# A change to a kernel

A Trainium2 kernel in Tile. Each change is traced through the code before it is run; then its result is given, and at the end why.

## The inputs

From the reference program:

~~~python
D_MODEL = 1024
BATCH = 1
SEQ = 2048
DEPTH = 1
HEAD_DIM = 64
CONV_WIDTH = D_MODEL // 2
CONV_GROUPS = CONV_WIDTH // HEAD_DIM
CONV_K = 3
LRU_WIDTH = D_MODEL
LRU_HEADS = LRU_WIDTH // HEAD_DIM
LRU_CONV_K = 4
LRU_C = 8.0
MIX_WIDTH = CONV_WIDTH + LRU_WIDTH
IN_COLS = 3 * CONV_WIDTH + 2 * LRU_WIDTH
D_FF = 4 * D_MODEL
EPS = 1e-6
kernel_name = "hymba_style_shortconv_rglru_block"
_drawn_inputs = setup_inputs
def setup_inputs(seed: int = 0) -> dict:
    key = jax.random.key(seed)
    ks = jax.random.split(key, 20)
    L = DEPTH
    nrm = jax.random.normal
    x = nrm(ks[0], (BATCH, SEQ, D_MODEL), jnp.float32)
    norm_mix_g = 1.0 + 0.02 * nrm(ks[1], (L, D_MODEL), jnp.float32)
    w_in = nrm(ks[2], (L, D_MODEL, IN_COLS), jnp.float32) * D_MODEL ** -0.5
    conv_w = nrm(ks[3], (L, CONV_K, CONV_WIDTH), jnp.float32) * CONV_K ** -0.5
    rnn_conv_w = nrm(ks[4], (L, LRU_CONV_K, LRU_WIDTH), jnp.float32) * LRU_CONV_K ** -0.5
    rnn_conv_b = 0.01 * nrm(ks[5], (L, LRU_WIDTH), jnp.float32)
    w_a = nrm(ks[6], (L, LRU_HEADS, HEAD_DIM, HEAD_DIM), jnp.float32) * HEAD_DIM ** -0.5
    b_a = 0.01 * nrm(ks[7], (L, LRU_WIDTH), jnp.float32)
    w_x = nrm(ks[8], (L, LRU_HEADS, HEAD_DIM, HEAD_DIM), jnp.float32) * HEAD_DIM ** -0.5
    b_x = 0.01 * nrm(ks[9], (L, LRU_WIDTH), jnp.float32)
    a_c = jax.random.uniform(ks[10], (L, LRU_WIDTH), jnp.float32, 0.9, 0.999)
    s = a_c ** (1.0 / LRU_C)
    lru_lambda = jnp.log(s) - jnp.log1p(-s)
    g_norm_conv = 1.0 + 0.02 * nrm(ks[11], (L, CONV_WIDTH), jnp.float32)
    g_norm_rnn = 1.0 + 0.02 * nrm(ks[12], (L, LRU_WIDTH), jnp.float32)
    w_out = nrm(ks[13], (L, MIX_WIDTH, D_MODEL), jnp.float32) * MIX_WIDTH ** -0.5
    norm_mlp_g = 1.0 + 0.02 * nrm(ks[14], (L, D_MODEL), jnp.float32)
    w_mlp_in = nrm(ks[15], (L, D_MODEL, D_FF), jnp.float32) * D_MODEL ** -0.5
    w_mlp_out = nrm(ks[16], (L, D_FF, D_MODEL), jnp.float32) * D_FF ** -0.5
    final_norm_g = 1.0 + 0.02 * nrm(ks[17], (D_MODEL,), jnp.float32)
    return {"x": x, "norm_mix_g": norm_mix_g, "w_in": w_in, "conv_w": conv_w,
            "rnn_conv_w": rnn_conv_w, "rnn_conv_b": rnn_conv_b,
            "w_a": w_a, "b_a": b_a, "w_x": w_x, "b_x": b_x,
            "lru_lambda": lru_lambda, "g_norm_conv": g_norm_conv,
            "g_norm_rnn": g_norm_rnn, "w_out": w_out, "norm_mlp_g": norm_mlp_g,
            "w_mlp_in": w_mlp_in, "w_mlp_out": w_mlp_out,
            "final_norm_g": final_norm_g}
def setup_inputs(seed=0):
    import zlib
    import numpy as np
    out = dict(_drawn_inputs(seed))
    spreads = {}
    factors = {'b_a': 28.086,
     'b_x': 21.869,
     'g_norm_conv': 82.129,
     'g_norm_rnn': 62.939,
     'norm_mlp_g': 13.776,
     'final_norm_g': 23.358}
    for name, (base, spread) in spreads.items():
        noise = np.random.default_rng([zlib.crc32(name.encode()), seed]).standard_normal(out[name].shape)
        drawn = base * np.exp(spread * noise) if base else spread * noise
        out[name] = __import__('jax').numpy.asarray(drawn.astype(out[name].dtype))
    for name, factor in factors.items():
        out[name] = (out[name] * factor).astype(out[name].dtype)
    return out
~~~

## The kernel

This version passes the check below.

~~~python
from contextlib import ExitStack
import concourse.bass as bass
import concourse.tile as tile
from concourse import mybir
from concourse._compat import with_exitstack
from concourse.masks import make_identity
F32 = mybir.dt.float32
F32R = mybir.dt.float32r
AF = mybir.ActivationFunctionType
ALU = mybir.AluOpType
MUL, ADD, SUB, MAX = ALU.mult, ALU.add, ALU.subtract, ALU.max
P = 128
SEQ = 2048
D = 1024
KD = D // P
TB = 512
NB = SEQ // TB
NT = TB // P
NLRU = 8
NCONV = 4
COL_B, COL_C, COL_V, COL_X, COL_G = 0, 512, 1024, 1536, 2560
DFF = 4096
NS = DFF // 512
EPS = 1e-6
SLOTS = 42
WSLOTS = 14
AHEAD = 2
OUT_AHEAD = 2
LEAD = 6
XLOAD = 13
XNORM = 14
ZPOOL = True
ROWS = [
    ("conv_w", 12),
    ("rnn_conv_w", 32),
    ("rnn_conv_b", 8),
    ("b_a", 8),
    ("b_x", 8),
    ("lru_lambda", 8),
    ("g_norm_conv", 4),
    ("g_norm_rnn", 8),
]
@with_exitstack
def block_kernel(
    ctx: ExitStack,
    tc: tile.TileContext,
    x,
    norm_mix_g,
    w_in,
    conv_w,
    rnn_conv_w,
    rnn_conv_b,
    w_a,
    b_a,
    w_x,
    b_x,
    lru_lambda,
    g_norm_conv,
    g_norm_rnn,
    w_out,
    norm_mlp_g,
    w_mlp_in,
    w_mlp_out,
    final_norm_g,
    out,
):
    nc = tc.nc
    V = nc.vector
    x = x[0]
    w_in = w_in[0]
    w_out = w_out[0]
    w1 = w_mlp_in[0]
    w2 = w_mlp_out[0]
    outf = out[0]
    cp = ctx.enter_context(tc.tile_pool(name="cp", bufs=1))
    hp = ctx.enter_context(tc.tile_pool(name="hp", bufs=2))
    tp = ctx.enter_context(tc.tile_pool(name="tp", bufs=SLOTS - WSLOTS))
    wp = ctx.enter_context(tc.tile_pool(name="wp", bufs=WSLOTS))
    sp = ctx.enter_context(tc.tile_pool(name="sp", bufs=4))
    psp = ctx.enter_context(
        tc.tile_pool(name="psp", bufs=4, space=bass.MemoryType.PSUM)
    )
    def temp(name, shape=(P, 2, TB), dt=F32):
        return tp.tile(list(shape), dt, tag="t", name=name)
    def wtile(name, shape, dt=F32):
        return wp.tile(list(shape), dt, tag="w", name=name)
    def psum(name, shape=(P, 2, TB)):
        return psp.tile(list(shape), F32, tag="ps", name=name)
    def small(name):
        return sp.tile([P, NT], F32, tag=name, name=name)
    def src_col(w, col):
        v = w[:, col : col + 256].rearrange("(k p) c -> p k c", p=P)
        return [v[:, 0:4, :], v[:, 4:8, :]], (P, 4, 256)
    def src_row(w, row):
        v = w[row : row + 256, :].rearrange("(j p) n -> p j n", p=P)
        return [v[:, 0:1, :], v[:, 1:2, :]], (P, 1, D)
    def src_quad(w, row):
        v = w[row : row + 512, :].rearrange("(h j p) n -> p h j n", p=P, j=2)
        return [
            v[:, i, :, 512 * c : 512 * c + 512] for i in range(2) for c in range(2)
        ], (P, 2, 512)
    units = []
    for b in range(NB):
        for pr in range(4):
            units.append(("x%d" % pr, src_col(w_in, COL_X + 256 * pr)))
            units.append(("g%d" % pr, src_col(w_in, COL_G + 256 * pr)))
        for pr in range(2):
            for nm, col in (("c", COL_C), ("v", COL_V), ("b", COL_B)):
                units.append((nm + str(pr), src_col(w_in, col + 256 * pr)))
        for pr in range(4):
            units.append(("oB%d" % pr, src_row(w_out, 512 + 256 * pr)))
        for pr in range(2):
            units.append(("oA%d" % pr, src_row(w_out, 256 * pr)))
        for g in range(2 * NS):
            units.append(("m%d" % g, src_col(w1, 256 * g)))
        for j in range(2):
            units.append(("r%d" % j, src_row(w2, DFF - 512 + 256 * j)))
    raws = {}
    splits = {}
    cursor = [0]
    def load_tiles(srcs, shape, name, new):
        tiles = []
        for s in srcs:
            r = new(name, shape)
            nc.sync.dma_start(r, s)
            tiles.append(r)
        return tiles
    def split_into(hi, lo, src, lo_engine=None):
        nc.scalar.copy(hi, src)
        (lo_engine or V).tensor_tensor(lo, src, hi.bitcast(F32), SUB)
    def load_unit(u):
        if u < len(units) and u not in raws and u not in splits:
            raws[u] = load_tiles(*units[u][1], "raw", wtile)
    def split_unit(u, lo_engine=None):
        if u >= len(units) or u in splits:
            return
        load_unit(u)
        shape = units[u][1][1]
        his, los = [], []
        for r in raws.pop(u):
            hi = wtile("w_hi", shape, F32R)
            lo = wtile("w_lo", shape, F32R)
            split_into(hi, lo, r, lo_engine)
            his.append(hi)
            los.append(lo)
        splits[u] = (his, los)
    def take(nm, ahead=AHEAD, lo_engine=None):
        u = cursor[0]
        assert units[u][0] == nm, (units[u][0], nm)
        cursor[0] += 1
        for v in range(u + 1, u + ahead + 1):
            load_unit(v)
        if ahead:
            load_unit(u + ahead + 1)
        for v in range(u + 1, u + ahead + 1):
            split_unit(v, lo_engine)
        return splits.pop(u)
    def passes(s, m):
        return [(s[0], m[0]), (s[0], m[1]), (s[1], m[0])]
    def mm_cols(ps, w, h, j, lo=0, hi=TB, ks=range(KD)):
        for k in ks:
            pl = passes(w, h)
            for i, (ws, hs) in enumerate(pl):
                nc.tensor.matmul(
                    ps[:, j, lo:hi],
                    ws[k // 4][:, k % 4, j * P : (j + 1) * P],
                    hs[:, k, lo:hi],
                    start=k == 0 and i == 0,
                    stop=k == KD - 1 and i == len(pl) - 1,
                )
    def col_unit(nm, h, ahead=AHEAD):
        w = take(nm, ahead)
        ps = psum("ps_" + nm[0])
        for ks in (range(4), range(4, KD)):
            for j in range(2):
                mm_cols(ps, w, h, j, ks=ks)
        return ps
    def mm_rows(ps, y, w, j, t, first, final):
        pl = passes(y, w)
        for i, (ys, ws) in enumerate(pl):
            for half in range(2):
                nc.tensor.matmul(
                    ps[:, half, :],
                    ys[:, j, t * P : (t + 1) * P],
                    ws[j][:, 0, half * 512 : (half + 1) * 512],
                    start=first and i == 0,
                    stop=final and i == len(pl) - 1,
                )
    ident = cp.tile([P, P], F32, name="ident")
    make_identity(nc, ident)
    ones = cp.tile([P, 1], F32, name="ones")
    nc.gpsimd.memset(ones, 1.0)
    xt = {}
    def load_x(b, ths=(0, 1)):
        for th in ths:
            for dh in range(2):
                r = temp("x")
                r0 = b * TB + th * 256
                nc.sync.dma_start(
                    r,
                    x[r0 : r0 + 256, dh * 512 : dh * 512 + 512].rearrange(
                        "(t p) d -> p t d", p=P
                    ),
                )
                xt[b, th, dh] = r
    def x_half(b, t, dh):
        return xt[b, t // 2, dh][:, t % 2, :]
    def gain(src):
        g = temp("gain", (P, D))
        nc.sync.dma_start(g, src[None, :].broadcast_to([P, D]))
        return g
    def load_gates():
        res = []
        for src in (w_a, w_x):
            r = temp("gate_raw", (P, NLRU, P))
            nc.gpsimd.memset(r, 0.0)
            sv = src[0].rearrange("(c e) i j -> e i c j", e=2)
            for e in range(2):
                nc.sync.dma_start(
                    r[64 * e : 64 * e + 64, :, 64 * e : 64 * e + 64], sv[e]
                )
            hi = temp("gate_hi", (P, NLRU, P), F32R)
            lo = temp("gate_lo", (P, NLRU, P), F32R)
            split_into(hi, lo, r, nc.gpsimd)
            res.append((hi, lo))
        return res
    load_x(0, (0,))
    gmix = gain(norm_mix_g[0])
    load_unit(0)
    load_x(0, (1,))
    load_unit(1)
    warm = cp.tile([P, 1], F32, name="warm")
    nc.scalar.activation(warm, ones, AF.Sqrt)
    nrows = sum(n for _, n in ROWS)
    prow = temp("prow", (P, P))
    srcs = dict(
        conv_w=conv_w[0].rearrange("k (c q) -> (k c) q", q=P),
        rnn_conv_w=rnn_conv_w[0].rearrange("k (c q) -> (k c) q", q=P),
        rnn_conv_b=rnn_conv_b.rearrange("o (c q) -> (o c) q", q=P),
        b_a=b_a.rearrange("o (c q) -> (o c) q", q=P),
        b_x=b_x.rearrange("o (c q) -> (o c) q", q=P),
        lru_lambda=lru_lambda.rearrange("o (c q) -> (o c) q", q=P),
        g_norm_conv=g_norm_conv.rearrange("o (c q) -> (o c) q", q=P),
        g_norm_rnn=g_norm_rnn.rearrange("o (c q) -> (o c) q", q=P),
    )
    off = {}
    o = 0
    for nm, n in ROWS:
        nc.sync.dma_start(prow[o : o + n, :], srcs[nm])
        off[nm] = o
        o += n
    def rstd_of(dst, v, n):
        a = small("rs_a")[:, :n]
        s = small("rs_s")[:, :n]
        q = small("rs_q")[:, :n]
        V.tensor_scalar(a, v, 1.0 / D, EPS, MUL, ADD)
        root = nc.scalar.activation(s, a, AF.Sqrt)
        V.reciprocal(s, s)
        if n == 1:
            V.scalar_tensor_tensor(q, s, a, s, MUL, MUL)
        else:
            V.tensor_mul(q, s, s)
            V.tensor_mul(q, q, a)
        V.tensor_scalar(q, q, -0.5, 1.5, MUL, ADD)
        V.tensor_mul(dst, s, q)
        return root.ins
    junk = [cp.tile([P, TB], F32, name="junk")] * 2
    HALF = [slice(0, 512), slice(512, D)]
    def norm_tile(b, t, g, spread=False):
        ss = small("ss")
        rs = small("rs")[:, 0:1]
        if spread:
            sq = junk
            xs = [x_half(b, t, i) for i in range(2)]
        else:
            xs = temp("xs")
            xs = [xs[:, i, :] for i in range(2)]
            sq = xs
        for i in range(2):
            nc.scalar.activation(
                sq[i], x_half(b, t, i), AF.Square, accum_out=ss[:, i : i + 1]
            )
        V.tensor_add(ss[:, 0:1], ss[:, 0:1], ss[:, 1:2])
        root = rstd_of(rs, ss[:, 0:1], 1)
        if spread:
            for i, sl in enumerate(HALF):
                nc.scalar.activation(xs[i], xs[i], AF.Copy, scale=rs)
                nc.gpsimd.tensor_tensor(xs[i], xs[i], g[:, sl], MUL)
            return xs, root
        for i, sl in enumerate(HALF):
            V.scalar_tensor_tensor(xs[i], x_half(b, t, i), rs, g[:, sl], MUL, MUL)
        return xs, root
    def new_h():
        return (
            hp.tile([P, KD, TB], F32R, tag="h", name="h_hi"),
            hp.tile([P, KD, TB], F32R, tag="h", name="h_lo"),
        )
    def to_h(xs, h, t, parts=1):
        ps = psum("tps", (P, KD, P))
        for k in range(KD):
            nc.tensor.transpose(ps[:, k, :], xs[k // 4][:, k % 4 * P : (k % 4 + 1) * P], ident)
        sl = slice(t * P, (t + 1) * P)
        w = KD // parts
        for i in range(parts):
            ks = slice(i * w, (i + 1) * w)
            hi = nc.scalar.copy(h[0][:, ks, sl], ps[:, ks, :])
            lo = V.tensor_sub(h[1][:, ks, sl], ps[:, ks, :], h[0][:, ks, sl].bitcast(F32))
        return hi.ins, lo.ins
    start_x = psum("start_x")
    with tc.manual_schedule(
        engines={nc.scalar.engine, nc.vector.engine, nc.tensor.engine}
    ):
        h = new_h()
        x01 = [norm_tile(0, t, gmix)[0] for t in range(2)]
        for t in range(2):
            to_h(x01[t], h, t)
        split_unit(0)
        w = take("x0", ahead=0)
        for j in range(2):
            mm_cols(start_x, w, h, j, 0, 256)
        x23 = [norm_tile(0, t, gmix)[0] for t in range(2, NT)]
        for t in range(2, NT):
            to_h(x23[t - 2], h, t)
        for j in range(2):
            mm_cols(start_x, w, h, j, 256, TB)
        split_unit(1)
    gates = load_gates()
    split_unit(2, nc.gpsimd)
    prm = cp.tile([P, nrows], F32, name="prm")
    pps = psum("pps", (P, P))
    nc.tensor.transpose(pps[:, :nrows], prow[:nrows, :], ident[:nrows, :nrows])
    V.tensor_copy(prm, pps[:, :nrows])
    def par(nm, i):
        return prm[:, off[nm] + i : off[nm] + i + 1]
    lam = prm[:, off["lru_lambda"] : off["lru_lambda"] + 8]
    L8 = [P, NLRU]
    l_neg = cp.tile(L8, F32, name="l_neg")
    l_abs = cp.tile(L8, F32, name="l_abs")
    l_u = cp.tile(L8, F32, name="l_u")
    l_d = cp.tile(L8, F32, name="l_d")
    l_w = cp.tile(L8, F32, name="l_w")
    l_w2 = cp.tile(L8, F32, name="l_w2")
    l_s = cp.tile(L8, F32, name="l_s")
    sp4 = cp.tile(L8, F32, name="sp4")
    sp8 = cp.tile(L8, F32, name="sp8")
    V.tensor_scalar(l_neg, lam, -1.0, 0.0, MUL, MAX)
    V.scalar_tensor_tensor(l_abs, l_neg, 2.0, lam, MUL, ADD)
    nc.scalar.activation(l_u, l_abs, AF.Exp, scale=-1.0)
    V.tensor_scalar(l_d, l_u, 2.0, None, ADD)
    V.reciprocal(l_d, l_d)
    V.tensor_mul(l_w, l_u, l_d)
    V.tensor_mul(l_w2, l_w, l_w)
    V.tensor_scalar(l_s, l_w2, 2.0 / 15, 2.0 / 13, MUL, ADD)
    for n in (11, 9, 7, 5, 3, 1):
        V.tensor_mul(l_s, l_s, l_w2)
        V.tensor_scalar(l_s, l_s, 2.0 / n, None, ADD)
    V.tensor_mul(l_s, l_s, l_w)
    V.tensor_add(l_s, l_s, l_neg)
    V.tensor_scalar(sp4, l_s, -4.0, None, MUL)
    V.tensor_scalar(sp8, l_s, -8.0, None, MUL)
    halo = cp.tile([P, NLRU, 3], F32, name="halo")
    haloc = cp.tile([P, NCONV, 2], F32, name="haloc")
    state = cp.tile([P, NLRU, 1], F32, name="state")
    nc.gpsimd.memset(halo, 0.0)
    nc.gpsimd.memset(haloc, 0.0)
    nc.gpsimd.memset(state, 0.0)
    def split_y(y, nm, c0):
        hi = temp("y_hi", dt=F32R)
        lo = temp("y_lo", dt=F32R)
        for j in range(2):
            g = par(nm, c0 + j)
            nc.scalar.activation(hi[:, j, :], y[:, j, :], AF.Copy, scale=g)
            V.scalar_tensor_tensor(
                lo[:, j, :], y[:, j, :], g, hi[:, j, :].bitcast(F32), MUL, SUB
            )
        return (hi, lo)
    def add_sq(acc, y, q):
        nc.gpsimd.tensor_tensor(q, y, y, MUL)
        if acc is None:
            return q
        nc.gpsimd.tensor_tensor(acc, acc, q, ADD)
        return acc
    def stats(acc, n, nm):
        nc.gpsimd.tensor_tensor(acc[:, 0, :], acc[:, 0, :], acc[:, 1, :], ADD)
        ps = psum("sps", (P, NT))
        for t in range(NT):
            nc.tensor.matmul(
                ps[:, t : t + 1],
                acc[:, 0, t * P : (t + 1) * P],
                ones,
                start=True,
                stop=True,
            )
        ss = small("ys_" + nm)
        V.tensor_scalar(ss, ps, float(D) / n, None, MUL)
        r = small("yr_" + nm)
        rstd_of(r, ss, NT)
        return r
    def lru_conv(pr, h, first=False):
        c0 = 2 * pr
        psx = start_x if first else col_unit("x%d" % pr, h)
        xr_in = temp("xr_in", (P, 2, TB + 3))
        nc.scalar.copy(xr_in[:, :, 0:3], halo[:, c0 : c0 + 2, :])
        nc.scalar.copy(xr_in[:, :, 3:], psx)
        nc.gpsimd.tensor_copy(halo[:, c0 : c0 + 2, :], xr_in[:, :, TB : TB + 3])
        xr = temp("xr")
        for j in range(2):
            c = c0 + j
            V.tensor_scalar(
                xr[:, j, :],
                xr_in[:, j, 0:TB],
                par("rnn_conv_w", c),
                par("rnn_conv_b", c),
                MUL,
                ADD,
            )
            for k in range(1, 4):
                V.scalar_tensor_tensor(
                    xr[:, j, :],
                    xr_in[:, j, k : k + TB],
                    par("rnn_conv_w", 8 * k + c),
                    xr[:, j, :],
                    MUL,
                    ADD,
                )
        xr_hl = (temp("xr_hi", dt=F32R), temp("xr_lo", dt=F32R))
        split_into(*xr_hl, xr)
        return xr, xr_hl
    def lru_gelu(pr, h):
        psg = col_unit("g%d" % pr, h)
        g = temp("g")
        s = temp("s")
        nc.scalar.copy(g, psg)
        nc.scalar.activation(s, psg, AF.Square)
        V.tensor_scalar(s, s, 0.044715, 1.0, MUL, ADD)
        V.tensor_mul(s, s, g)
        return g, s
    def lru_scan(pr, xrs, gs, acc):
        c0 = 2 * pr
        xr, xr_hl = xrs
        g, s = gs
        r = temp("r")
        gi = temp("gi")
        for j in range(2):
            c = c0 + j
            pr_ = psum("psri")
            for half, wg in enumerate(gates):
                pl = passes(wg, xr_hl)
                for i, (ws, xsrc) in enumerate(pl):
                    nc.tensor.matmul(
                        pr_[:, half, :],
                        ws[:, c, :],
                        xsrc[:, j, :],
                        start=i == 0,
                        stop=i == len(pl) - 1,
                    )
            nc.scalar.activation(r[:, j, :], pr_[:, 0, :], AF.Sigmoid, bias=par("b_a", c))
            nc.scalar.activation(gi[:, j, :], pr_[:, 1, :], AF.Sigmoid, bias=par("b_x", c))
        nc.gpsimd.tensor_tensor(gi, gi, xr, MUL)
        v = temp("v")
        for j in range(2):
            c = c0 + j
            nc.scalar.activation(v[:, j, :], r[:, j, :], AF.Tanh, scale=sp4[:, c : c + 1])
        nc.scalar.activation(s, s, AF.Tanh, scale=0.7978845608028654)
        for j in range(2):
            c = c0 + j
            nc.scalar.activation(r[:, j, :], r[:, j, :], AF.Exp, scale=sp8[:, c : c + 1])
        V.scalar_tensor_tensor(v, r, 1.0, v, ADD, MUL)
        V.tensor_scalar(r, v, 1.0, None, ADD)
        V.scalar_tensor_tensor(v, v, 2.0, v, ADD, MUL)
        nc.scalar.activation(v, v, AF.Sqrt, scale=-1.0)
        V.tensor_mul(gi, gi, v)
        for j in range(2):
            c = c0 + j
            V.tensor_tensor_scan(
                v[:, j, :], r[:, j, :], gi[:, j, :], state[:, c, :], MUL, ADD
            )
        nc.gpsimd.tensor_copy(state[:, c0 : c0 + 2, :], v[:, :, TB - 1 : TB])
        V.scalar_tensor_tensor(s, s, 1.0, g, ADD, MUL)
        V.scalar_tensor_tensor(s, v, 0.5, s, MUL, MUL)
        return s, add_sq(acc, s, v)
    def conv_c(pr, h):
        psc = col_unit("c%d" % pr, h)
        gc = temp("gc")
        nc.scalar.copy(gc, psc)
        return gc
    def conv_v(pr, h, gc):
        c0 = 2 * pr
        psv = col_unit("v%d" % pr, h)
        cv = temp("cv", (P, 2, TB + 2))
        nc.scalar.copy(cv[:, :, 0:2], haloc[:, c0 : c0 + 2, :])
        V.tensor_mul(cv[:, :, 2:], psv, gc)
        nc.gpsimd.tensor_copy(haloc[:, c0 : c0 + 2, :], cv[:, :, TB : TB + 2])
        u = temp("u")
        for j in range(2):
            c = c0 + j
            V.tensor_scalar(u[:, j, :], cv[:, j, 0:TB], par("conv_w", c), None, MUL)
            for k in range(1, 3):
                V.scalar_tensor_tensor(
                    u[:, j, :],
                    cv[:, j, k : k + TB],
                    par("conv_w", 4 * k + c),
                    u[:, j, :],
                    MUL,
                    ADD,
                )
        return u, cv[:, :, 0:TB]
    def conv_b(pr, h, acc, uq):
        u, q = uq
        psb = col_unit("b%d" % pr, h)
        V.tensor_mul(u, psb, u)
        return u, add_sq(acc, u, q)
    class Quad:
        ORDER = (1, 7, 2, 5, 6, 3, 4)
        def __init__(self, sg):
            self.sg = sg
            self.zz = [None, None]
            self.ready = {}
        def load(self):
            raw = load_tiles(*src_quad(w2, 512 * self.sg), "w2", temp)
            self.b11, self.b12, self.b21, self.b22 = raw
        def lhs(self, i):
            za, zb = self.zz
            a11, a21 = za[:, :, 0:256], za[:, :, 256:512]
            if zb is not None:
                a12, a22 = zb[:, :, 0:256], zb[:, :, 256:512]
            tt = nc.gpsimd.tensor_tensor
            if i == 1:
                return a11
            if i == 2:
                return a12
            if i == 4:
                return a22
            if i == 7:
                self.s = temp("s23", (P, 2, 2, 256))
                tt(self.s[:, 0], a11, a21, SUB)
                return self.s[:, 0]
            if i == 5:
                tt(a21, a21, a22, ADD)
                return a21
            if i == 6:
                tt(self.s[:, 1], a21, a11, SUB)
                return self.s[:, 1]
            if i == 3:
                tt(a12, a12, self.s[:, 1], SUB)
                return a12
        def rhs(self, i):
            tt = nc.gpsimd.tensor_tensor
            if i == 1:
                return self.b11
            if i == 2:
                return self.b21
            if i == 3:
                return self.b22
            if i == 7:
                t3 = temp("t3")
                tt(t3, self.b22, self.b12, SUB)
                return t3
            if i == 5:
                tt(self.b12, self.b12, self.b11, SUB)
                return self.b12
            if i == 6:
                self.t2 = temp("t2")
                tt(self.t2, self.b22, self.b12, SUB)
                return self.t2
            if i == 4:
                tt(self.b21, self.b21, self.t2, SUB)
                return self.b21
        def prepare(self, i):
            z = temp("z_hl", (P, 2, 2, 256), F32R)
            split_into(z[:, 0], z[:, 1], self.lhs(i), nc.gpsimd if ZPOOL else V)
            hi = temp("w_hi", dt=F32R)
            lo = temp("w_lo", dt=F32R)
            split_into(hi, lo, self.rhs(i))
            self.ready[i] = ((z[:, 0], z[:, 1]), (hi, lo))
        def multiply(self, i, acc):
            z, w = self.ready.pop(i)
            ps = psum("pso")
            pl = passes(z, w)
            for t in range(2):
                for p in range(2):
                    for n, (zs, ws) in enumerate(pl):
                        nc.tensor.matmul(
                            ps[:, t, :],
                            zs[:, p, t * P : (t + 1) * P],
                            ws[:, p, :],
                            start=p == 0 and n == 0,
                            stop=p == 1 and n == len(pl) - 1,
                        )
            if i in (1, 5, 6, 7) and self.sg == 0:
                nc.scalar.copy(acc[i], ps)
            else:
                V.tensor_add(acc[i], ps, acc[i])
    def split_plain(zz):
        hi = temp("z_hi", dt=F32R)
        lo = temp("z_lo", dt=F32R)
        split_into(hi, lo, zz)
        return hi, lo
    def multiply_plain(zs, ws, b, t):
        ps = psum("pso")
        for f in range(2):
            for j in range(2):
                mm_rows(ps, zs[f], ws[f], j, t, f == 0 and j == 0, f == 1 and j == 1)
        for dh in range(2):
            xv = x_half(b, t, dh)
            V.tensor_add(xv, ps[:, dh], xv)
    def finish(b):
        gfin = gain(final_norm_g)
        q = nc.gpsimd if b + 1 < NB else nc.sync
        for t in range(NT):
            ss = small("ss")
            rs = small("rs")[:, 0:1]
            for i in range(2):
                nc.scalar.activation(
                    junk[i], x_half(b, t, i), AF.Square, accum_out=ss[:, i : i + 1]
                )
            V.tensor_add(ss[:, 0:1], ss[:, 0:1], ss[:, 1:2])
            rstd_of(rs, ss[:, 0:1], 1)
            r0 = b * TB + t * P
            for i, sl in enumerate(HALF):
                xv = x_half(b, t, i)
                V.scalar_tensor_tensor(xv, xv, rs, gfin[:, sl], MUL, MUL)
                q.dma_start(outf[r0 : r0 + P, sl], xv)
    for b in range(NB):
        accA = accB = None
        ysB, ysA = [None] * 4, [None] * 2
        xr = lru_conv(0, h, b == 0)
        for pr in range(4):
            gs = lru_gelu(pr, h)
            nxt = lru_conv(pr + 1, h) if pr < 3 else conv_c(0, h)
            ysB[pr], accB = lru_scan(pr, xr, gs, accB)
            xr = nxt
        load_x(b)
        u = conv_v(0, h, xr)
        ysA[0], accA = conv_b(0, h, accA, u)
        gc = conv_c(1, h)
        u = conv_v(1, h, gc)
        rB = stats(accB, D, "B")
        ysA[1], accA = conv_b(1, h, accA, u)
        po = [psum("po") for _ in range(NT)]
        for pr in range(4):
            w = take("oB%d" % pr, ahead=OUT_AHEAD)
            y = split_y(ysB[pr], "g_norm_rnn", 2 * pr)
            for t in range(NT):
                for j in range(2):
                    mm_rows(po[t], y, w, j, t, pr == 0 and j == 0, pr == 3 and j == 1)
        for t in range(NT):
            for dh in range(2):
                xv = x_half(b, t, dh)
                V.scalar_tensor_tensor(xv, po[t][:, dh], rB[:, t : t + 1], xv, MUL, ADD)
        rA = stats(accA, 512, "A")
        gmlp = gain(norm_mlp_g[0])
        po = [psum("po") for _ in range(NT)]
        ws = [take("oA0", ahead=2, lo_engine=nc.gpsimd), take("oA1", ahead=0)]
        ys = [split_y(ysA[pr], "g_norm_conv", 2 * pr) for pr in range(2)]
        h2 = new_h()
        xs = None
        for t in range(NT):
            for pr in range(2):
                for j in range(2):
                    mm_rows(po[t], ys[pr], ws[pr], j, t, pr == 0 and j == 0, pr == 1 and j == 1)
            for dh in range(2):
                xv = x_half(b, t, dh)
                V.scalar_tensor_tensor(xv, po[t][:, dh], rA[:, t : t + 1], xv, MUL, ADD)
            prev = xs
            xs, root = norm_tile(b, t, gmlp)
            if t:
                with tc.issue_after(root):
                    to_h(prev, h2, t - 1)
        quads = [Quad(sg) for sg in range(NS)]
        def square(g, ps):
            zz = temp("zz")
            nc.scalar.activation(zz, ps, AF.Relu)
            nc.scalar.activation(zz, zz, AF.Square)
            quads[g // 2].zz[g % 2] = zz
        quads[0].load()
        w = take("m0", ahead=0)
        ps = psum("psz")
        mm_cols(ps, w, h2, 0, 0, 256)
        mm_cols(ps, w, h2, 1, 0, 256, range(4))
        last_act, last_dve = to_h(xs, h2, NT - 1, 2)
        mm_cols(ps, w, h2, 1, 0, 256, range(4, KD))
        for j in range(2):
            mm_cols(ps, w, h2, j, 256, TB)
        c = cursor[0]
        with tc.issue_after(last_act), tc.issue_after(last_dve):
            split_unit(c)
            load_unit(c + 1)
        square(0, ps)
        acc = {1: temp("acc1"), 5: temp("acc5"), 6: temp("acc6"), 7: temp("acc7")}
        acc[2] = xt[b, 0, 0]
        acc[3] = xt[b, 0, 1]
        acc[4] = xt[b, 1, 0]
        seq = [("m", 1)]
        for sg in range(NS - 1):
            seq += [("m", 2 * sg + 2)] + [("p", sg, i) for i in Quad.ORDER[:4]]
            seq += [("m", 2 * sg + 3)] + [("p", sg, i) for i in Quad.ORDER[4:]]
        seq += [("t", t) for t in range(NT)]
        prods = [n for n, it in enumerate(seq) if it[0] == "p"]
        more = b + 1 < NB
        done = 0
        for n, it in enumerate(seq):
            while done < len(prods) and prods[done] <= n + LEAD:
                _, sg, i = seq[prods[done]]
                za, zb = quads[sg].zz
                if za is None or (zb is None and i not in (1, 7)):
                    break
                quads[sg].prepare(i)
                done += 1
                if i == 6 and sg + 2 < NS:
                    quads[sg + 1].load()
            if it[0] == "m":
                g = it[1]
                ps = col_unit("m%d" % g, h2, ahead=0)
                square(g, ps)
                c = cursor[0]
                split_unit(c)
                load_unit(c + 1)
                if more and g == XLOAD:
                    gmix = gain(norm_mix_g[0])
                    load_x(b + 1)
                if more and g == XNORM:
                    xsn = [norm_tile(b + 1, t, gmix, spread=True)[0] for t in range(NT)]
            elif it[0] == "p":
                _, sg, i = it
                quads[sg].multiply(i, acc)
                if sg == NS - 2:
                    if i == 6:
                        split_unit(cursor[0] + 1)
                        load_unit(cursor[0] + 2)
                        zl = [split_plain(zz) for zz in quads[NS - 1].zz]
                        if more:
                            h = new_h()
                            to_h(xsn[0], h, 0)
                    if i == 3 and more:
                        to_h(xsn[1], h, 1)
                    if i == 4:
                        if more:
                            to_h(xsn[2], h, 2)
                        x11, x12 = xt[b, 0, 0], xt[b, 0, 1]
                        x21, x22 = xt[b, 1, 0], xt[b, 1, 1]
                        for dst, src in (
                            (x11, acc[1]),
                            (acc[6], acc[1]),
                            (acc[5], acc[6]),
                            (x12, acc[5]),
                            (x22, acc[5]),
                            (x22, acc[7]),
                            (acc[7], acc[6]),
                            (x21, acc[7]),
                        ):
                            nc.gpsimd.tensor_tensor(dst, dst, src, ADD)
            else:
                t = it[1]
                if t == 0:
                    wl = [take("r%d" % j, ahead=0) for j in range(2)]
                multiply_plain(zl, wl, b, t)
                if more and t == 0:
                    to_h(xsn[3], h, 3)
                    split_unit(cursor[0])
                    load_unit(cursor[0] + 1)
                if more and t == 2:
                    split_unit(cursor[0] + 1)
                    gates = load_gates()
        if more:
            finish(b)
    finish(NB - 1)
_INS = ["x", "norm_mix_g", "w_in", "conv_w", "rnn_conv_w", "rnn_conv_b", "w_a", "b_a",
        "w_x", "b_x", "lru_lambda", "g_norm_conv", "g_norm_rnn", "w_out", "norm_mlp_g",
        "w_mlp_in", "w_mlp_out", "final_norm_g"]
_OUTS = [((1, 2048, 1024), "float32")]
def kernel(**inputs):
    import numpy as _np
    import concourse.bacc as _bacc
    import concourse.tile as _tile
    from concourse import mybir as _mybir
    from concourse.bass_utils import run_bass_kernel_spmd as _run
    nc = _bacc.Bacc("TRN2", target_bir_lowering=False, num_devices=1)
    arrays, args = {}, []
    for name in _INS:
        a = _np.ascontiguousarray(inputs[name])
        arrays[f"in_{name}_dram"] = a
        args.append(nc.dram_tensor(f"in_{name}_dram", a.shape, _mybir.dt.from_np(a.dtype), kind="ExternalInput").ap())
    for i, (shape, dtype) in enumerate(_OUTS):
        dt = _mybir.dt.from_np(_np.dtype(dtype))
        args.append(nc.dram_tensor(f"out_{i}_dram", shape, dt, kind="ExternalOutput").ap())
    with _tile.TileContext(nc) as tc:
        block_kernel(tc, *args)
    r = _run(nc, [arrays], core_ids=[0])
    return r.results[0]["out_0_dram"]
~~~

## The check

Each version is built for the chip and then run in the instruction-level simulator with its race detector on. The run must end, and the outputs must be finite and agree with the reference within bounds. A version can fail by a data race, a semaphore race, a deadlock, NaN or inf, wrong values, a read of memory that it has not written, or a refusal by the build. The simulator fills memory that was never written with NaN and refuses most reads of bytes that still belong to an earlier tile. Tile gives a tile its slot at its first write; tiles of one tag take their slots in the order in which the code first writes them, while other ready work may be reordered; a deadlock over slots is found when the kernel is built.

## Change 1, to the kernel above

~~~diff
--- before.py
+++ after.py
@@ -62,6 +62,7 @@
     w_mlp_in,
     w_mlp_out,
     final_norm_g,
+    x_t,
     out,
 ):
     nc = tc.nc
@@ -188,9 +189,10 @@
                 )
     ident = cp.tile([P, P], F32, name="ident")
     make_identity(nc, ident)
-    ones = cp.tile([P, 1], F32, name="ones")
+    ones = cp.tile([P, P], F32, name="ones")
     nc.gpsimd.memset(ones, 1.0)
     xt = {}
+    xtt = {}
     def load_x(b, ths=(0, 1)):
         for th in ths:
             for dh in range(2):
@@ -203,6 +205,18 @@
                     ),
                 )
                 xt[b, th, dh] = r
+    def load_xt(b, ths=None):
+        for q in range(2 if ths else 4):
+            r = temp("xT", (P, 4, 256) if ths else (P, 2, TB))
+            if ths:
+                th = ths[0]
+                c0 = b * TB + th * 256
+                src = x_t[q * 512 : q * 512 + 512, c0 : c0 + 256]
+                xtt[b, q, th] = r
+            else:
+                src = x_t[q * 256 : q * 256 + 256, b * TB : b * TB + TB]
+                xtt[b, q] = r
+            nc.sync.dma_start(r, src.rearrange("(k p) s -> p k s", p=P))
     def x_half(b, t, dh):
         return xt[b, t // 2, dh][:, t % 2, :]
     def gain(src):
@@ -224,13 +238,16 @@
             split_into(hi, lo, r, nc.gpsimd)
             res.append((hi, lo))
         return res
+    g_row = temp("g_row", (KD, P))
     load_x(0, (0,))
-    gmix = gain(norm_mix_g[0])
+    nc.sync.dma_start(g_row, norm_mix_g[0].rearrange("(k p) -> k p", p=P))
+    load_xt(0, (0,))
     load_unit(0)
     load_x(0, (1,))
+    load_xt(0, (1,))
     load_unit(1)
     warm = cp.tile([P, 1], F32, name="warm")
-    nc.scalar.activation(warm, ones, AF.Sqrt)
+    nc.scalar.activation(warm, ones[:, 0:1], AF.Sqrt)
     nrows = sum(n for _, n in ROWS)
     prow = temp("prow", (P, P))
     srcs = dict(
@@ -264,32 +281,41 @@
         V.tensor_scalar(q, q, -0.5, 1.5, MUL, ADD)
         V.tensor_mul(dst, s, q)
         return root.ins
-    junk = [cp.tile([P, TB], F32, name="junk")] * 2
+    junk = cp.tile([P, TB], F32, name="junk")
     HALF = [slice(0, 512), slice(512, D)]
-    def norm_tile(b, t, g, spread=False):
+    def norm_tile(b, t, g):
         ss = small("ss")
         rs = small("rs")[:, 0:1]
-        if spread:
-            sq = junk
-            xs = [x_half(b, t, i) for i in range(2)]
-        else:
-            xs = temp("xs")
-            xs = [xs[:, i, :] for i in range(2)]
-            sq = xs
+        xs = temp("xs")
         for i in range(2):
             nc.scalar.activation(
-                sq[i], x_half(b, t, i), AF.Square, accum_out=ss[:, i : i + 1]
+                xs[:, i, :], x_half(b, t, i), AF.Square, accum_out=ss[:, i : i + 1]
             )
         V.tensor_add(ss[:, 0:1], ss[:, 0:1], ss[:, 1:2])
         root = rstd_of(rs, ss[:, 0:1], 1)
-        if spread:
-            for i, sl in enumerate(HALF):
-                nc.scalar.activation(xs[i], xs[i], AF.Copy, scale=rs)
-                nc.gpsimd.tensor_tensor(xs[i], xs[i], g[:, sl], MUL)
-            return xs, root
         for i, sl in enumerate(HALF):
-            V.scalar_tensor_tensor(xs[i], x_half(b, t, i), rs, g[:, sl], MUL, MUL)
+            V.scalar_tensor_tensor(xs[:, i, :], x_half(b, t, i), rs, g[:, sl], MUL, MUL)
         return xs, root
+    def norm_rows(b, ts):
+        n = len(ts)
+        s2 = [small("s2_%d" % i)[:, :n] for i in range(2)]
+        rs = small("rs_x")[:, :n]
+        for i in range(2):
+            for k, t in enumerate(ts):
+                nc.scalar.activation(
+                    junk, x_half(b, t, i), AF.Square, accum_out=s2[i][:, k : k + 1]
+                )
+        V.tensor_add(s2[0], s2[0], s2[1])
+        rstd_of(rs, s2[0], n)
+        diag = temp("diag", (P, n, P))
+        for k in range(n):
+            V.tensor_scalar(diag[:, k, :], ident, rs[:, k : k + 1], None, MUL)
+        ps = psum("bc", (P, n * P))
+        nc.tensor.matmul(ps, ones, diag.rearrange("p n q -> p (n q)"), start=True, stop=True)
+        return ps
+    def scale_rows(r, k0, ps, n):
+        for k in range(n):
+            V.scalar_tensor_tensor(r[:, k, :], r[:, k, :], gmix[:, k0 + k : k0 + k + 1], ps, MUL, MUL)
     def new_h():
         return (
             hp.tile([P, KD, TB], F32R, tag="h", name="h_hi"),
@@ -298,7 +324,7 @@
     def to_h(xs, h, t, parts=1):
         ps = psum("tps", (P, KD, P))
         for k in range(KD):
-            nc.tensor.transpose(ps[:, k, :], xs[k // 4][:, k % 4 * P : (k % 4 + 1) * P], ident)
+            nc.tensor.transpose(ps[:, k, :], xs[:, k // 4, k % 4 * P : (k % 4 + 1) * P], ident)
         sl = slice(t * P, (t + 1) * P)
         w = KD // parts
         for i in range(parts):
@@ -306,23 +332,28 @@
             hi = nc.scalar.copy(h[0][:, ks, sl], ps[:, ks, :])
             lo = V.tensor_sub(h[1][:, ks, sl], ps[:, ks, :], h[0][:, ks, sl].bitcast(F32))
         return hi.ins, lo.ins
+    gmix = cp.tile([P, KD], F32, name="gmix")
     start_x = psum("start_x")
     with tc.manual_schedule(
         engines={nc.scalar.engine, nc.vector.engine, nc.tensor.engine}
     ):
         h = new_h()
-        x01 = [norm_tile(0, t, gmix)[0] for t in range(2)]
-        for t in range(2):
-            to_h(x01[t], h, t)
-        split_unit(0)
-        w = take("x0", ahead=0)
-        for j in range(2):
-            mm_cols(start_x, w, h, j, 0, 256)
-        x23 = [norm_tile(0, t, gmix)[0] for t in range(2, NT)]
-        for t in range(2, NT):
-            to_h(x23[t - 2], h, t)
-        for j in range(2):
-            mm_cols(start_x, w, h, j, 256, TB)
+        gps = psum("gps", (P, KD))
+        nc.tensor.transpose(gps, g_row, ident[:KD, :KD])
+        V.tensor_copy(gmix, gps)
+        for th in range(2):
+            sl = slice(256 * th, 256 * th + 256)
+            bc = norm_rows(0, (2 * th, 2 * th + 1))
+            for q in range(2):
+                r = xtt[0, q, th]
+                ks = slice(4 * q, 4 * q + 4)
+                scale_rows(r, 4 * q, bc, 4)
+                split_into(h[0][:, ks, sl], h[1][:, ks, sl], r)
+            if th == 0:
+                split_unit(0)
+                w = take("x0", ahead=0)
+            for j in range(2):
+                mm_cols(start_x, w, h, j, 256 * th, 256 * th + 256)
         split_unit(1)
     gates = load_gates()
     split_unit(2, nc.gpsimd)
@@ -387,7 +418,7 @@
             nc.tensor.matmul(
                 ps[:, t : t + 1],
                 acc[:, 0, t * P : (t + 1) * P],
-                ones,
+                ones[:, 0:1],
                 start=True,
                 stop=True,
             )
@@ -612,7 +643,7 @@
             rs = small("rs")[:, 0:1]
             for i in range(2):
                 nc.scalar.activation(
-                    junk[i], x_half(b, t, i), AF.Square, accum_out=ss[:, i : i + 1]
+                    junk, x_half(b, t, i), AF.Square, accum_out=ss[:, i : i + 1]
                 )
             V.tensor_add(ss[:, 0:1], ss[:, 0:1], ss[:, 1:2])
             rstd_of(rs, ss[:, 0:1], 1)
@@ -698,6 +729,9 @@
         seq += [("t", t) for t in range(NT)]
         prods = [n for n, it in enumerate(seq) if it[0] == "p"]
         more = b + 1 < NB
+        def x_to_h(q):
+            ks = slice(2 * q, 2 * q + 2)
+            split_into(h[0][:, ks], h[1][:, ks], xtt[b + 1, q])
         done = 0
         for n, it in enumerate(seq):
             while done < len(prods) and prods[done] <= n + LEAD:
@@ -717,10 +751,12 @@
                 split_unit(c)
                 load_unit(c + 1)
                 if more and g == XLOAD:
-                    gmix = gain(norm_mix_g[0])
                     load_x(b + 1)
+                    load_xt(b + 1)
                 if more and g == XNORM:
-                    xsn = [norm_tile(b + 1, t, gmix, spread=True)[0] for t in range(NT)]
+                    bc = norm_rows(b + 1, range(NT))
+                    for q in range(4):
+                        scale_rows(xtt[b + 1, q], 2 * q, bc, 2)
             elif it[0] == "p":
                 _, sg, i = it
                 quads[sg].multiply(i, acc)
@@ -731,12 +767,12 @@
                         zl = [split_plain(zz) for zz in quads[NS - 1].zz]
                         if more:
                             h = new_h()
-                            to_h(xsn[0], h, 0)
+                            x_to_h(0)
                     if i == 3 and more:
-                        to_h(xsn[1], h, 1)
+                        x_to_h(1)
                     if i == 4:
                         if more:
-                            to_h(xsn[2], h, 2)
+                            x_to_h(2)
                         x11, x12 = xt[b, 0, 0], xt[b, 0, 1]
                         x21, x22 = xt[b, 1, 0], xt[b, 1, 1]
                         for dst, src in (
@@ -756,7 +792,7 @@
                     wl = [take("r%d" % j, ahead=0) for j in range(2)]
                 multiply_plain(zl, wl, b, t)
                 if more and t == 0:
-                    to_h(xsn[3], h, 3)
+                    x_to_h(3)
                     split_unit(cursor[0])
                     load_unit(cursor[0] + 1)
                 if more and t == 2:
@@ -777,8 +813,9 @@
     from concourse.bass_utils import run_bass_kernel_spmd as _run
     nc = _bacc.Bacc("TRN2", target_bir_lowering=False, num_devices=1)
     arrays, args = {}, []
-    for name in _INS:
-        a = _np.ascontiguousarray(inputs[name])
+    for name in _INS + ["x_t"]:
+        a = inputs["x"][0].T if name == "x_t" else inputs[name]
+        a = _np.ascontiguousarray(a)
         arrays[f"in_{name}_dram"] = a
         args.append(nc.dram_tensor(f"in_{name}_dram", a.shape, _mybir.dt.from_np(a.dtype), kind="ExternalInput").ap())
     for i, (shape, dtype) in enumerate(_OUTS):
~~~

### Trace

1. The hunks in order.
- Signature: new DRAM argument `x_t` before `out`.
- `ones` grows from [128,1] to [128,128] in `cp`; new dict `xtt`.
- `load_xt`: new tiles of tag "t", (P,4,256) or (P,2,512), DMA from `x_t` on the sync queue.
- Start: `g_row` (8,128) of tag "t" replaces `gain(norm_mix_g[0])`; two `load_xt(0, ...)` calls; `warm` reads `ones[:, 0:1]`.
- `junk` becomes one tile; `norm_tile` loses `spread` and returns a 3-D `xs`; new `norm_rows` (small tags `s2_0`, `s2_1`, `rs_x`, "t" tile `diag`, PSUM `bc` of tag "ps") and `scale_rows`.
- `to_h` indexes `xs[:, k // 4, ...]`.
- Manual block: `gmix` [128,8] in `cp`, PSUM `gps`, a loop over `th` filling `h` from `xtt`.
- `stats` uses `ones[:, 0:1]`; `finish` uses `junk`.
- MLP loop: `x_to_h`, `load_xt(b + 1)` at g=13, `norm_rows`/`scale_rows` at g=14; four `to_h` calls replaced.
- Host: `x_t = x[0].T`, shape (1024, 2048), appended to the inputs, so it lands before `out` as the signature wants.

2. Layout. Old `to_h` gave `h[p, k, tok] = xn[tok, k*128+p]`. For `ths=(th,)`, q=0,1 read rows q*512..q*512+511, "(k p) s -> p k s" gives k=0..3, so d = (4q+k)*128+p, columns th*256..+255; these go to `ks = 4q..4q+3`, `sl = 256*th..`. For `ths=None`, q=0..3 read rows q*256.., d = (2q+k)*128+p; `x_to_h(q)` writes `ks = 2q, 2q+1` over all 512 tokens. Last trip b=2: columns 1536..2047, rows up to 1023, in bounds. `(0,)` is a non-empty tuple, so `if ths` holds for th=0.

3. `gmix`. `g_row[k, p] = g[k*128+p]`; the transpose with `ident[:8, :8]` gives `gps[p, k]`, copied to `gmix` before the first `scale_rows` in program order. Index `k0 + k` is 4q+k or 2q+k, matching step 2. The rebinding at XLOAD is gone, so the closure always sees the `cp` tile.

4. `norm_rows`. `s2[i][:, k]` is written for every k < n before `tensor_add`. `rstd_of` with n=2 or 4 takes the tensor branch that `stats` runs with n=4. `diag[p, k, q] = ident[p, q] * rs[p, k]`; the matmul gives `ps[m, k*128+q] = sum_p diag[p, k, q] = rs[q, k]`, the rstd of token k*128+q in every partition. For th=1, ts=(2,3) covers tokens 256..511 of the block, equal to the columns of `xtt[0, q, 1]`. Output width is 256 or 512 fp32; the Trainium skill, PSUM — Partial Sum Buffer, allows one matmul at most 512 fp32 columns in one bank, and 512 fits exactly. Both operands are F32 in SBUF, K=128, M=128, `start=True`.

5. `scale_rows` legality: in0 SBUF, pointer scalar SBUF, in1 PSUM, one PSUM tensor input, all from partition 0, shapes [128,256] or [128,512] on both sides. `split_into` writes F32R `hi` on ScalarE from an SBUF source and `lo` on VectorE, covering all k and all columns of `h` once. `r` has been loaded by DMA before each read, under its own key.

6. PSUM slots (4 of tag "ps"). First-write order in the manual block: `gps`, `bc0`, `start_x`, `bc1`. `gps` frees after the copy, each `bc` after its 8 `scale_rows` ops. At most 4 live, then `pps` takes a freed slot. On PE, `bc1` follows the first `mm_cols` and waits only on VectorE ops issued earlier in that order. At g=14, `bc` is read only by `scale_rows`, which depends on the `xT` DMAs, not on later PE work. No PSUM cycle on its own.

7. Tag "t" at start (28 slots): x 4, xT 4, `g_row`, `prow`, `diag` 2, then 6 gate tiles: under 20.

8. Is tag "t" exhausted around g=13 and 14? Seq indices: m1 at 0; each sg takes 9 items from 1+9sg; m13 is n=51, m14 n=55, p(6,1),(6,7),(6,2),(6,5) n=56..59, m15 n=60, p(6,6),(6,3),(6,4) n=61..63. LEAD=6 prepares p(6,1) at n=50, breaks? `za` for sg=6 is g=12 (n=46), present; p(6,7) at n=51 before m13; p(6,2) at n=52 and p(6,5) at n=53, with `zb` present. p(6,6) at n=55, before m14.

9. Live "t" tiles that cannot free before a later multiply, at m13 (n=51): x(b) 4, acc 4 = 8. Prepared p(5,6),(5,3),(5,4) hold 9 tiles; their multiplies come at n=52..54, after the loads in code, but need no new "t" tile. So they can drain while the loads stall, provided PE is not blocked. Tiles that may be pinned at the write of `xT`: 8; p(6,1), p(6,7) 6, whose multiplies follow m14 and possibly `bc`; quad 6 b11, b12, b21, b22 4; `s23` 1; zz12, zz13 2; total at most 21. New x 4 and xT 4 give at most 29 if p(6,1), p(6,7) stay pinned.

10. Do they? PSUM tiles share tag "ps" and are first written in code order, so `pso` of p(6,1) (n=56) comes after `bc` (n=55). `bc` needs `diag`, which follows in tag order every "t" tile written earlier: xT, the prepares p(6,2), p(6,5), p(6,6) and zz14. So all of these must hold slots before `diag`. Count at `diag`: x(b) 4, acc 4; prepared p(6,1),(6,7),(6,2),(6,5),(6,6) 15 = 23. b22 (needed by p(6,3)), b21 and t2 (p(6,4)) = 26. zz12: a21 last read in lhs(6), free. zz13: a12, a22 needed by p(6,3), p(6,4) = 27. `s23` needed by lhs(3) = 28. That already fills 28 without next-block tiles, which disagrees with the passing code, so the count needs rechecking.

11. Recheck against the old code. It held gmix 1 and x(b+1) 4, plus zz14, over the same point. There, with `spread=True`, n=55 allocated no PSUM after m14 and no "t" tile; but m14's `square` writes zz14 after the p(6,6) prepare. `pso` of p(6,1) needs only PSUM order: after `ps_m` of m14, not after zz14. So in the old code m14's matmuls run, then p(6,1), p(6,7) and further multiplies take the remaining PSUM slots and free their "t" tiles, letting p(6,5), p(6,6), zz14 be written late. The count of step 10 stands; the old code escaped through that path.

12. New code: `bc` sits between `ps_m` (m14) and `pso` of p(6,1) in tag "ps" order. No sg=6 multiply can first-write PSUM before `bc`; `bc` needs `diag`; `diag` needs a slot with 28 from step 10 plus xT 4 (read only after `bc`), zz14 and itself: 34, even with x(b+1) freed after the squares. 34 > 28, and every holder waits on `bc` or on something after it. The cycle arises for b=0 whatever the schedule.

13. Rest: `junk` writes are ordered write after write on ScalarE by Tile; `to_h` still serves `h2` with the 3-D `xs`, index equivalent. SBUF growth is about 0.5 KiB for `ones` plus small tags, not summed.

14. Values, shapes and operands trace correctly. The slot cycle of step 12 follows from the first-write order of tags "t" and "ps" and is found at build. A space refusal from the small growth is only possible. The forecast is a deadlock over slots.

Verdict before the run: it deadlocks (chance of passing: 10 in 100).

### Result

The version deadlocked.

~~~text
DeadlockException: Deadlock detected!
Tile w_lo_3998 (needed by I-4001, InstTensorTensor from kernel.py::131) is waiting for a slot of tag 't' of pool 'tp' (bufs=28); all of that tag's slots are held by acc1_2148, acc5_2149, acc6_2150, acc7_2151, s23_3882, w2_3732, w2_3734, w2_3736, w_hi_3863, w_hi_3886, w_hi_3975, w_hi_3997, w_lo_3864, w_lo_3887, w_lo_3976, xT_3964, xT_3966, xT_3968, xT_3970, x_1122, x_1124, x_1126, x_1128, z_hl_3860, z_hl_3881, z_hl_3972, z_hl_3993, zz_3941.
Tile w_hi_4384 (needed by I-4386, InstTensorCopy from kernel.py::130) is waiting for a slot of tag 'w' of pool 'wp' (bufs=14); all of that tag's slots are held by raw_4299, raw_4301, w_hi_4092, w_hi_4096, w_hi_4265, w_hi_4269, w_hi_4291, w_hi_4295, w_lo_4093, w_lo_4097, w_lo_4266, w_lo_4270, w_lo_4292, w_lo_4296.
If the tiles on a line above must be live at the same time, raise bufs= for their tag or give some of them another tag.
  line 824, in kernel: with _tile.TileContext(nc) as tc:
~~~

## Trying a fix

Step 12 found this cycle: `w_lo_3998` waits behind 28 holders, four of them `xT`; `diag` waits behind it, and the multiplies that would free slots wait behind `bc`. A repair must take `diag` out of tag "t"; `junk` has its 512 columns without new space.

~~~diff
--- before.py
+++ after.py
@@ -308,9 +308,10 @@
         V.tensor_add(s2[0], s2[0], s2[1])
         rstd_of(rs, s2[0], n)
-        diag = temp("diag", (P, n, P))
         for k in range(n):
-            V.tensor_scalar(diag[:, k, :], ident, rs[:, k : k + 1], None, MUL)
+            V.tensor_scalar(
+                junk[:, k * P : (k + 1) * P], ident, rs[:, k : k + 1], None, MUL
+            )
         ps = psum("bc", (P, n * P))
-        nc.tensor.matmul(ps, ones, diag.rearrange("p n q -> p (n q)"), start=True, stop=True)
+        nc.tensor.matmul(ps, ones, junk[:, : n * P], start=True, stop=True)
         return ps
     def scale_rows(r, k0, ps, n):
~~~

`bc` no longer needs a slot of tag "t", and all four `xT` tiles already hold theirs. So `bc` can be scaled in and released, and `p(6,1)` and `p(6,7)` free six slots, enough for `w_lo_3998`, four tiles of `p(6,6)` and `zz14`. Later squares wait until the matmul has read `junk`, a wait on earlier work. SBUF gains nothing. A later slot cycle, a tight space total or a value fault may still be hidden, but a pass is more likely. Chance of passing: 80 in 100.

The patched version passed the check.

The run confirms that moving the diagonal blocks to `junk` cures the fault: it clears the cycle, no second fault lay behind it, and it fits the space; the patched version was not run on a chip. "A repair must take `diag` out of tag "t"" is too strong, since moving `diag` and `bc` behind the sg=6 multiplies at n=56..59 would also break the cycle. The price is overlap: later squares wait for the matmul's read of `junk`.

## Why change 1 failed

The deciding rule is the check's: tiles of one tag are first written in code order. The change made a cycle under it at `g == XNORM`, where `ps = psum("bc", ...)` precedes the `pso` tiles of sg=6 in one tag while its operand queued in the other behind the prepares that `LEAD = 6` issued. Before the change no PSUM tile stood between m14 and those `pso` tiles, so the multiplies could drain tag "t".

On a chip. The build stops while the instructions are being ordered, so no program exists and nothing reaches a chip.

The trace in hindsight. The trace's forecast was right, and step 12 decided it.

Step 10 overcounts with "t2 (p(6,4)) = 26" and "`s23` needed by lhs(3) = 28". The GpSimd ops in `rhs(4)` and `lhs(3)` write no new tile and may run early, so both tiles can free after the p(6,6) split. That gives 26. Step 11's "The count of step 10 stands" falls with it, and step 12's "34" is 32, still over 28.

The message puts the stall earlier than `diag`. Step 9's "29" also counts as pinned the new `x` tiles, but they free after the squares, and b11, but its last read, in `rhs(5)`, writes no new tile and may run early, which leaves 24; the message lists four `x` tiles, likely those of the current block. The space doubt of step 14 is settled by the patched version, which passed with the same `cp` and `sp` tiles.

To carry over. When a change inserts a PSUM tile into a software-pipelined loop, and the tile depends on an SBUF tile that must wait for its own slot, find which later tiles of the same PSUM tag it now precedes. Count every tile of the SBUF tag that cannot free before the inserted PSUM tile is written, the new tiles and the long-lived ones included, against `bufs`.
